# A change to a kernel

A Trainium2 kernel in raw Bass. Each change is traced through the code before it is run; then its result is given, and at the end why.

## The inputs

From the reference program:

~~~python
D_MODEL = 2048
BATCH = 1
SEQ = 256
DEPTH = 1
CHUNK = 64
N_MEM = 256
N_BRANCH = 3
D_CONV = D_MODEL // 2
CONV_WIDTH = 31
ATTN_HEAD_DIM = 64
D_ATTN = D_MODEL // 2
N_ATTN_HEADS = D_ATTN // ATTN_HEAD_DIM
LEFT_CHUNKS = 8
BAND = LEFT_CHUNKS + 1
MAX_REL = 256
N_MEM_HEADS = 4
D_MEM = D_MODEL // 2
MEM_HEAD_DIM = D_MEM // N_MEM_HEADS
D_FF = ((8 * D_MODEL // 3 + 255) // 256) * 256
FFN_CONV_WIDTH = 3
D_IN = 2 * D_CONV + 3 * D_ATTN + D_MEM + N_BRANCH * D_MODEL
SPLITS = (2 * D_CONV, 2 * D_CONV + 3 * D_ATTN, 2 * D_CONV + 3 * D_ATTN + D_MEM)
EPS = 1e-6
NEG_INF = -1e30
HEAD_DIM = 64
N_MIXERS = 4
HEADS_PER_MIXER = 8
GROUP_WIDTH = HEADS_PER_MIXER * HEAD_DIM
MIX_WIDTH = N_MIXERS * GROUP_WIDTH
N_HEADS_TOTAL = N_MIXERS * HEADS_PER_MIXER
SCALE = HEAD_DIM ** -0.5
REL_BUCKETS = 32
REL_MAX_DIST = 2048
DILATED_CONFIGS = ((128, 1), (512, 4), (2048, 16))
SWA_WINDOW = 128
SWA_KV_HEADS = 2
MOBA_BLOCK = 256
MOBA_TOPK = 3
NSA_KV_HEADS = 2
NSA_CMP_BLOCK = 32
def setup_inputs(seed=0):
    out = dict(first_inputs(seed))
    for name, value in second_inputs(seed + 1).items():
        if name != "x":
            out[name + "_2"] = value
    return out
def setup_inputs(seed=0):
    import zlib
    import numpy as np
    out = dict(_drawn_inputs(seed))
    spreads = {}
    factors = {'mem_norm_g': 7.987,
     'gate_b': 2.787,
     'conv_b': 2.804,
     'conv_ln_b': 5.496,
     'rel_bias': 4.691,
     'ffn_conv_b': 2.709,
     'norm1_g_2': 8.0,
     'norm2_g_2': 3.362,
     'nsa_pe_k_2': 8.0,
     'nsa_cmp_w1_k_2': 2.932,
     'nsa_cmp_w2_k_2': 2.779,
     'sinks_2': 64.0,
     'mix_norm_g_2': 8.0,
     'final_g_2': 7.968}
    for name, (base, spread) in spreads.items():
        noise = np.random.default_rng([zlib.crc32(name.encode()), seed]).standard_normal(out[name].shape)
        drawn = base * np.exp(spread * noise) if base else spread * noise
        out[name] = __import__('jax').numpy.asarray(drawn.astype(out[name].dtype))
    for name, factor in factors.items():
        out[name] = (out[name] * factor).astype(out[name].dtype)
    return out
~~~

## The kernel

This version passes the check below. Parts that the changes do not touch are left out, as marked.

~~~python
from contextlib import ExitStack, contextmanager
import numpy as np
import concourse.bass as bass
from concourse import mybir
F32 = mybir.dt.float32
F32R = mybir.dt.float32r
U32 = mybir.dt.uint32
ALU = mybir.AluOpType
ACT = mybir.ActivationFunctionType
AX = mybir.AxisListType
P = 128
S = 256
D = 2048
DC = D // P
HALF = D // 2
HC = HALF // P
# ... lines 17 to 19 left out
FC = DFF // P
G1 = FC // 4
# ... lines 22 to 25 left out
RAW = 4
SPL = 4
AHEAD = SPL - 1
POOLC = 75
SCRATCH = 2048
POOL_AT = SCRATCH + 128
# ... lines 32 to 38 left out
    for _, n, who in PHASES:
# ... lines 40 to 46 left out
BASE = {}
_at = 0
for _name, _n, _ in PHASES:
    BASE[_name] = _at
# ... lines 51 to 92 left out
class Tile:
    def __init__(self, k, i=None, n=0, body=None):
        self.k, self.i, self.n, self.body = k, i, n, k if body is None else body
    def __add__(self, m):
        return Tile(self.k + m, self.i, self.n, self.body)
    def plus(self, value, slope):
        return value if self.i is None else value + slope * self.i
    def count(self):
        return self.plus(self.k + 1, self.n)
    def emptied(self, who):
        if self.i is None:
            return OWN[:max(self.k + 1, 0)].count(who)
        each = OWN[self.body:self.body + self.n].count(who)
        if each == 0:
            return OWN[:self.k + 1 + self.n].count(who)
        return OWN[:self.k + 1 + self.n].count(who) - each + each * self.i
class Tally:
    def __init__(self, sem):
        self.sem, self.n, self.i, self.per = sem, 0, None, 0
# ... lines 112 to 123 left out
def wait(eng, sem, value):
    if not isinstance(value, int) or value > 0:
        eng.wait_ge(sem, value)
# ... lines 127 to 172 left out
    out, at = [], 0
    for kind, _, c in SECOND:
        out.append(at)
        at = at if (kind == "quad" and c < 3) or (kind == "three" and c < 2) else 1 - at
# ... lines 177 to 201 left out
NORMS = [("mem", 16), ("x", 16), ("lnmean", 8), ("lnvar", 8), ("ffn", 16), ("final", 16),
         ("norm1", 16), ("mixb", 4), ("mixd", 4), ("mixa", 4), ("mixc", 4), ("norm2", 16), ("final2", 16)]
NORM_AT = {n: k for k, (n, _) in enumerate(NORMS)}
# ... lines 205 to 212 left out
for _name, _ in NORMS:
# ... lines 214 to 217 left out
SPLITS = [("mem", 16), ("x", 16), ("oa", 8), ("om", 8), ("cv", 8), ("merged", 16), ("ffn", 16),
          ("norm1", 16), ("mixb", 4), ("mixd", 4), ("mixa", 4), ("mixc", 4), ("norm2", 16)]
SPLIT_AT, _at = {}, 0
for _name, _n in SPLITS:
    SPLIT_AT[_name] = (_at, _n)
# ... lines 223 to 230 stand in the diff
          cmpmask_d, tab_d, sinks_d, rbias_d, router_d, gd_d, w2_d, pe_d, grp_d, tri_d, out, fbias_d):
    with ExitStack() as ctx:
# ... lines 233 to 236 left out
        def sem(name):
            return ctx.enter_context(nc.semaphore(name))
        pool = sb("pool", [P, POOLC, S])
        xw_hi = nc.alloc_sbuf_tensor_at("xw_hi", [P, DC, P], F32R, offset=POOL_AT + 16 * 1024)
# ... lines 241 to 246 stand in the diff
        a_both = sb("a_both", [P, 2, DC, S], F32R)
        a_hi, a_lo = a_both[:, 0, :, :], a_both[:, 1, :, :]
        h_hi = sb("h_hi", [P, 4, S], F32R)
        h_lo = sb("h_lo", [P, 4, S], F32R)
# ... lines 251 to 254 left out
        rstd = sb("rstd", [P, S])
        var = sb("var", [P, S])
        mod = sb("mod", [P, 96])
# ... lines 258 to 263 left out
        psT = ps("psT", [P, 2, 1024])
# ... lines 265 to 271 left out
        landed = [sem(f"tile_landed{s}") for s in range(RAW)]
        hi_done, lo_done, used = sem("tile_hi_done"), sem("tile_lo_done"), sem("tile_multiplied")
        emptied = {"A": sem("sums_emptied_act"), "D": sem("sums_emptied_dve")}
        L = {n: sem(f"loaded_{n}") for n in
             ("par", "par_mem", "mem0", "mem1", "mem2", "mem3", "x", "x_again", "ident", "tables", "sinks", "cmp", "gd", "router", "crow")}
        names = ["ones_set", "squares_ready", "sums_part", "variance_ready", "std_ready", "normed_ready",
# ... lines 278 to 286 left out
                 "expert_turned", "expert_down", "group_out", "group_added", "rows_hi", "rows_lo",
# ... lines 288 to 297 stand in the diff
            at, width = PCOL[name]
            if j is None:
                return par[:, at:at + width]
            return par[:, at + j:at + j + n] if isinstance(j, int) else par[:, bass.ds(j + at, n)]
        def chunks(a, n):
            return pool[:, a:a + n, :]
        def flat(a, n):
            return pool[:, a:a + n, :].rearrange("p c s -> p (c s)")
        X, MEMX, KM, VM = 0, 16, 32, 40
        QM, Q, CV = 48, 56, 64
        K, V = 16, 24
        SQ = 64
        SQLN = 48
        WHOLE = 56
# ... lines 312 to 320 stand in the diff
        GELU = 64
# ... lines 322 to 325 left out
        GDRAW, RRAW = 60, 60
# ... lines 327 to 332 stand in the diff
        _cols = [0]
# ... lines 334 to 340 left out
        zero = col(1)
# ... lines 342 to 358 left out
        def _(sp):
            def load_tile(t):
                wait(sp, lo_done, (t + -RAW).count())
                sp.dma_start(raw[:, t.k % RAW, :], tiles[t.k if t.i is None else t.i * t.n + t.k])\
                    .then_inc(landed[t.k % RAW], 16)
# ... lines 364 to 381 left out
            def load_tiles(first, end):
                with sp.Fori(0, (end - first) // 4) as i:
                    for k in range(4):
                        load_tile(Tile(first + k, i, 4))
            def load_piece(k, p):
                sp.dma_start(raw[:, k, 512 * p:512 * p + 512], tiles[k, :, 512 * p:512 * p + 512])\
                    .then_inc(pieces_landed[k][p], 16)
            for g in range(4):
                sp.dma_start(chunks(MEMX + 4 * g, 4), mem_d[:, 4 * g:4 * g + 4, :]).then_inc(L[f"mem{g}"], 16)
                load_piece(0, g)
            for p in range(4):
# ... lines 393 to 399 stand in the diff
                    sp.wait_ge(W["masks_set"], 1)
                for u in local_ticks(n - 6, 0, len(LOCAL_UNITS)) + local_ticks(n - 6, 1, len(LOCAL_UNITS)):
                    load_bias(LOCAL_UNITS, u, 4, SC1)
# ... lines 403 to 429 stand in the diff
                    if u == 0:
                        sp.wait_ge(W["bias_rows_stored"], 16)
                    load_bias(SECOND_UNITS, u, 20, SC2)
            sp.wait_ge(W["group_ids"], 1)
            group = [sp.value_load(idx_big[0:1, 0:1], min_val=0, max_val=3)]
            t = BASE["moe"]
            wait(sp, lo_done, t - RAW + 1)
# ... lines 437 to 443 stand in the diff
                    t = Tile(at + k)
                    if t.k == BASE["moe"]:
                        continue
                    wait(sp, lo_done, (t + -RAW).count())
                    sp.dma_start(raw[:, t.k % RAW, :], tiles[group[s] * 48 + (BASE["moe"] + 12 * j + 4 * part + k)])\
                        .then_inc(landed[t.k % RAW], 16)
# ... lines 450 to 463 left out
        def _(act):
# ... lines 465 to 524 left out
            def last_square(name, c, src, sq):
                if c == 0:
                    act.wait_ge(W["lanes_added"], 3 * RUN.index(name) + 2)
                nc.scalar.activation(pool[:, sq + 4 + c, :], pool[:, src + 12 + c, :], ACT.Square)\
                    .then_inc(W["last_squares"], 1)
            def gain_square(g, c):
                if c == 0 and g > 1:
                    act.wait_ge(W["gain_lanes"], g - 1)
                ins = nc.scalar.activation(pool[:, GAIN_SQ + 4 * (g % 2) + c, :], pool[:, H + 4 * g + c, :], ACT.Square,
                                           scale=pc("final_norm_g", 4 * g + c))
                if g == 3:
                    ins.then_inc(W["gain_last_squares"], 1)
                elif c == 3:
# ... lines 538 to 545 stand in the diff
                for c in range(DC):
                    pair_waits(name, c)
                    nc.scalar.activation(a_hi[:, c, :], pool[:, src + c, :], ACT.Identity, bias=bias[:, c:c + 1])\
                        .then_inc(W["act_hi_ready"], 1)
            def std(name):
                act.wait_ge(W["variance_ready"], NORM_AT[name] + 1)
                nc.scalar.activation(var[:, :], var[:, :], ACT.Sqrt).then_inc(W["std_ready"], 1)
            def hi(name, src, dst, bias=None, pre=None, part=None):
                for c in range(SPLIT_AT[name][1]) if part is None else part:
                    if pre:
                        act.wait_ge(W["normed_ready"], PRE_AT[pre] + c + 1)
                    nc.scalar.activation(a_hi[:, dst + c, :], one(name, src, c), ACT.Identity,
                                         bias=zero if bias is None else bias[:, c:c + 1])\
# ... lines 559 to 587 left out
            def mem_hi(g):
                for c in range(4 * g, 4 * g + 4):
                    nc.scalar.activation(a_hi[:, c, :], pool[:, MEMX + c, :], ACT.Identity, bias=zero,
                                         scale=pc("mem_norm_g", c)).then_inc(W["act_hi_ready"], 1)
# ... lines 592 to 607 left out
            for k in range(HC):
# ... lines 609 to 619 left out
                if k == 4:
                    act.wait_ge(L["x"], 16)
                if 4 <= k < 7:
                    group_squares("x", k - 4, X, SQ)
                if k == 7:
# ... lines 625 to 630 stand in the diff
            hi("x", X, 0, pre="x", part=range(12, 16))
            linear("qm", HC, QM, 1.0 / 16)
# ... lines 633 to 636 left out
            with act.Fori(0, HC // 4) as i:
                for k in range(4):
# ... lines 639 to 641 left out
                    nc.scalar.activation(pool[:, bass.ds(i * 4 + (K + k), 1), :], src, ACT.Identity, bias=zero,
                                         scale=upper_half)
                    nc.scalar.activation(pool[:, bass.ds(i * 4 + (KM + k), 1), :], src, ACT.Identity, bias=zero,
                                         scale=lower_half).then_inc(W["lower_copied"], 1)
# ... lines 646 to 658 left out
            def gate_sigmoid(n):
                t = Tile(BASE["gates"] + n)
                act.wait_ge(emptied["D"], t.emptied("D"))
                nc.scalar.activation(pool[:, gate_slot(n), :], pool[:, gate_slot(n), :], ACT.Sigmoid,
                                     bias=pc("gate_b", n)).then_inc(W["gate_done"], 1)
# ... lines 664 to 697 left out
            for k in range(HC):
                lower_pair("ym", k)
                if k == 1:
                    std("lnvar")
                    for c in range(HC):
                        act.wait_ge(W["normed_ready"], PRE_AT["lnvar"] + c + 1)
                        nc.scalar.activation(cv[:, c, :], cv[:, c, :], ACT.Silu,
                                             bias=pc("ln_b", c)).then_inc(W["cv_silu"], 1)
# ... lines 706 to 714 left out
            for k in range(4, HC):
                act.wait_ge(W["merged_ready"], HC + k + 1)
                if k == 4:
                    act.wait_ge(used, BASE["wo"])
                hi("merged", B1, -8, part=range(2 * k, 2 * k + 2))
            nc.scalar.activation(warm_root, zero, ACT.Sqrt)
            for k in range(DC):
                split(Tile(BASE["wo"] + k) + AHEAD)
                act.wait_ge(emptied["D"], OWN[:BASE["wo"] + k + 1].count("D"))
                if k >= 12:
                    last_square("ffn", k - 12, H, SQ)
                elif k % 4 == 3:
# ... lines 727 to 735 stand in the diff
                nc.scalar.activation(us[:, k, 2:2 + S], psT[:, (t + k).k % 2, S:2 * S], ACT.Copy).then_inc(W["ffn_lower"], 1)
            def up_last_tap(t, k, g, half):
                f = 8 * g + (4 * half + k)
                act.wait_ge(emptied["D"], (t + k).emptied("D"))
                nc.scalar.activation(pool[:, YS + k, :], us[:, k, 2:2 + S], ACT.Identity, scale=pc("fconv_w", 2 * 88 + f),
                                     bias=pc("fconv_b", f)).then_inc(W["ffn_y"], 1)
            def up_silu(k, g, half):
                act.wait_ge(W["taps_done"], 8 * g + (4 * half + k + 1))
                nc.scalar.activation(pool[:, YS + k, :], pool[:, YS + k, :], ACT.Silu).then_inc(W["silu_done"], 1)
            def hidden_hi(t, g):
                act.wait_ge(W["pairs_read"], 4 * g + 6)
                act.wait_ge(used, t.count())
                nc.scalar.activation(h_hi[:, :, :], chunks(HF, 4), ACT.Copy).then_inc(W["hidden_hi"], 1)
            def ffn_groups():
                b = BASE["ffn"]
                for n in range(8):
# ... lines 752 to 758 stand in the diff
                def ffn_group(i, b8, last):
                    for n in range(12):
# ... lines 761 to 763 left out
                        if last and n == 11:
                            act.wait_ge(W["pairs_read"], 4 * G1 + 1)
# ... lines 766 to 788 left out
                for k in range(4):
# ... lines 790 to 800 left out
                    for c in range(4):
                        if c < 3:
                            act.wait_ge(W["tail_chunk"], c + 1)
                        else:
# ... lines 805 to 812 stand in the diff
                .then_inc(W["std_ready"], 1)
# ... lines 814 to 816 left out
            hi_shifted("norm1", PRE, mod[:, 0:16])
# ... lines 818 to 820 left out
            act.wait_ge(L["gd"], 16)
# ... lines 822 to 842 left out
            for n, (kind, dest, x) in enumerate(SECOND):
# ... lines 844 to 870 left out
                elif kind == "rows":
                    act.wait_ge(used, t.count())
                    sums = psT[:, SLOT2[n], 0:S]
                    if dest - K2 in SECOND_KEYS:
                        nc.scalar.activation(pool[:, dest, :], sums, ACT.Identity, bias=zero, scale=upper_half)
                        nc.scalar.activation(pool[:, SECOND_KEYS[dest - K2], :], sums, ACT.Identity, bias=zero,
                                             scale=lower_half).then_inc(emptied["A"], 1)
# ... lines 878 to 888 left out
            for g in range(4):
# ... lines 890 to 892 left out
                for c in range(4 * g, 4 * g + 4):
# ... lines 894 to 899 left out
                    nc.scalar.activation(pool[:, PRE + c, :], pool[:, H + c, :], ACT.Identity, bias=zero,
                                         scale=scale2[:, c:c + 1]).then_inc(W["pre_ready"], 1)
# ... lines 902 to 913 left out
            t = Tile(BASE["moe"])
# ... lines 915 to 921 stand in the diff
                                     ACT.Copy).then_inc(W["expert_hi"] if p < 3 else hi_done, 1)
# ... lines 923 to 1052 left out
        def _(pe):
            def idle_products(n, into=None):
                for _ in range(n):
                    nc.tensor.matmul(psS[:, 1, 0:P] if into is None else into, ones[:, :], ones[:, :],
                                     start=True, stop=True)
            def begin(t):
                pe.wait_ge(lo_done, t.count())
                for who in "AD":
                    wait(pe, emptied[who], (t + -2).emptied(who))
            def three(ps_out, w, x_hi, x_lo, k, first, last):
                slot = w.k % SPL
                wh, wl = w_hi[:, slot, k * P:k * P + P], w_lo[:, slot, k * P:k * P + P]
                nc.tensor.matmul(ps_out, wh, x_hi, start=first, stop=False)
                nc.tensor.matmul(ps_out, wh, x_lo, start=False, stop=False)
                return nc.tensor.matmul(ps_out, wl, x_hi, start=False, stop=last)
            def chunk_split(name, k):
                if name:
                    pe.wait_ge(W["act_lo_ready"], SPLIT_AT[name][0] + k + 1)
# ... lines 1071 to 1080 left out
            def long_product(t, k, at=0):
                dst = psT[:, t.k % 2, 0:2 * S].rearrange("p (h s) -> p h s", h=2)
                nc.tensor.matmul(dst, w_hi[:, t.k % SPL, k * P:k * P + P], a_both[:, :, (k + at) % DC, :],
                                 start=k == 0, stop=False)
# ... lines 1085 to 1093 stand in the diff
                        last = short_product(t, x, at)
                last.then_inc(used, 1)
            def wide_half(t, half, fresh=None, at=0, done=None):
                if half == 0:
                    begin(t)
# ... lines 1099 to 1204 left out
            def run_last(name, c, sq, into=psN):
                pe.wait_ge(W["last_squares"], 4 * RUN.index(name) + c + 1)
                last = nc.tensor.matmul(into, ones[:, :], pool[:, sq + 4 + c, :], start=False,
                                        stop=c == 3 and name not in ("final", "final2"))
                if c == 3 and name != "final2":
                    last.then_inc(W["sums_part"], 3)
# ... lines 1211 to 1236 left out
                                last = nc.tensor.matmul(dst[:, 0:NCMP], q, keys_c[unit["half"]], start=True, stop=True)
# ... lines 1238 to 1352 left out
            with pe.Fori(0, 2) as i:
                for k in range(4):
                    wide_twos(Tile(BASE["wo"] + 4 + k, i, 4), 8)
            for k in range(4):
                wide_twos(Tile(BASE["wo"] + 12 + k), 8)
                if k == 1:
# ... lines 1359 to 1379 stand in the diff
                    for k in range(4):
                        wide_twos(t + k)
# ... lines 1382 to 1807 left out
        def _(dve):
# ... lines 1809 to 1811 left out
            def lo(t):
                if t.i is None and t.k >= NT:
                    return
                dve.wait_ge(hi_done, t.count())
                nc.vector.tensor_tensor(w_lo[:, t.k % SPL, :], raw[:, t.k % RAW, :],
                                        w_hi[:, t.k % SPL, :].bitcast(F32), ALU.subtract).then_inc(lo_done, 1)
# ... lines 1818 to 1825 left out
            def root(name, width, src=psN):
# ... lines 1827 to 1831 left out
                nc.vector.reciprocal(rstd[:, :], var[:, :]).then_inc(W["rstd_ready"], 1)
                dve.wait_ge(W["rstd_ready"], ROOT_AT[name] + 1)
            def root_both():
                dve.wait_ge(W["gain_sums"], 1)
                nc.vector.tensor_scalar(var[:, :], psN, 1.0 / D, EPS, ALU.mult, ALU.add)\
                    .then_inc(W["variance_ready"], 1)
                dve.wait_ge(W["variance_ready"], NORM_AT["final"] + 1)
                nc.vector.scalar_tensor_tensor(pool[:, VAR2, :], var[:, :], EPS * D, psM, ALU.mult, ALU.add)\
                    .then_inc(W["variance_ready"], 1)
# ... lines 1841 to 1854 stand in the diff
                        continue
                    dve.wait_ge(W["act_hi_ready"], SPLIT_AT[name][0] + 2 * p + 2)
                    nc.vector.tensor_tensor(a_lo[:, 2 * p:2 * p + 2, :], chunks(src + 2 * p, 2),
                                            a_hi[:, 2 * p:2 * p + 2, :].bitcast(F32), ALU.subtract)\
                        .then_inc(W["act_lo_ready"], 2)
            def normed(name, src, dst, gain, part=None):
                for c in range(dict(NORMS)[name]) if part is None else part:
                    nc.vector.scalar_tensor_tensor(one(name, dst, c), one(name, src, c), gain[:, c:c + 1],
                                                   rstd[:, :], ALU.mult, ALU.mult).then_inc(W["normed_ready"], 1)
# ... lines 1864 to 1957 left out
                    nc.vector.tensor_copy(pool[:, KM + k, :], psT[:, t.k % 2, 0:S]).then_inc(emptied["D"], 1)
# ... lines 1959 to 1985 left out
                    nc.vector.tensor_copy(rcol, psP[:, 0:2]).then_inc(W["rstd_columns_copied"], 1)
# ... lines 1987 to 1990 left out
            for k in range(1, 4):
                lo(Tile(BASE["vm"] + k) + AHEAD)
                normed("x", X, X, pc("mix_norm_g"), range(6 * k - 6, min(6 * k, DC)))
            for k in range(4):
                lo(Tile(BASE["vm"] + 4 + k) + AHEAD)
                if k:
                    act_lo("x", X, 0, part=range(4 * k - 4, 4 * k))
# ... lines 1998 to 2014 stand in the diff
            with dve.Fori(0, HC // 4) as i:
                for k in range(4):
                    t = Tile(BASE["k"] + k, i, 4)
                    lo(t + AHEAD)
                    dve.wait_ge(W["lower_copied"], i * 4 + (2 * HC + k + 1))
# ... lines 2020 to 2025 left out
            for n in range(2 * HC):
# ... lines 2027 to 2030 left out
                glu = pool[:, GLU + n % 4, :]
                nc.vector.tensor_tensor(glu, psT[:, t.k % 2, 0:S], glu, ALU.add).then_inc(emptied["D"], 1)
# ... lines 2033 to 2063 left out
                    nc.vector.tensor_tensor(gate, psT[:, t.k % 2, 0:S], gate, ALU.add).then_inc(emptied["D"], 1)
# ... lines 2065 to 2075 left out
                    nc.vector.tensor_tensor(whole, halves[:, :, 0, :], whole, ALU.add).then_inc(emptied["D"], 1)
# ... lines 2077 to 2088 left out
            nc.vector.tensor_scalar(rstd[:, :], psN, 1.0 / HALF, None, ALU.mult).then_inc(W["variance_ready"], 1)
# ... lines 2090 to 2101 left out
            for k in range(HC):
                gated("yc", B0, B1, [k])
                if 2 <= k <= 5:
# ... lines 2105 to 2142 stand in the diff
                f = 8 * g + (4 * half + k)
                dve.wait_ge(W["ffn_y"], 8 * g + (4 * half + k + 1))
                y = pool[:, YS + k, :]
                link(nc.vector.scalar_tensor_tensor(y, us[:, k, 1:1 + S], pc("fconv_w", 88 + f), y, ALU.mult, ALU.add))
# ... lines 2147 to 2155 left out
                nc.vector.tensor_tensor(a, psT[:, (t + k).k % 2, :], a, ALU.add).then_inc(emptied["D"], 1)
            def hidden_lo(g):
                dve.wait_ge(W["hidden_hi"], g + 1)
                nc.vector.tensor_tensor(h_lo[:, :, :], chunks(HF, 4), h_hi[:, :, :].bitcast(F32), ALU.subtract)\
                    .then_inc(W["hidden_lo"], 1)
                dve.wait_ge(W["hidden_lo"], g + 1)
# ... lines 2162 to 2179 stand in the diff
                            elif n <= 4:
# ... lines 2181 to 2206 left out
                ffn_group(G1 - 2, Tile(b + 8 + 12 * (G1 - 2)), True)
                up_taps(3, G1 - 1, 1)
                up_pair(3, G1 - 1, 1)
                dve.wait_ge(W["hidden_hi"], G1)
# ... lines 2211 to 2217 stand in the diff
                link(nc.vector.tensor_tensor(gain1[:, :], scale1[:, :], pc("final_norm_g"), ALU.mult))
# ... lines 2219 to 2223 left out
                for k in range(4):
# ... lines 2225 to 2242 left out
                    for g in (2, 3) if k == 3 else (k,):
                        ins = nc.vector.tensor_tensor(chunks(PRE + 4 * g, 4), chunks(H + 4 * g, 4),
                                                      gain1[:, 4 * g:4 * g + 4].unsqueeze(2).to_broadcast([P, 4, S]),
# ... lines 2246 to 2252 stand in the diff
            lo(Tile(BASE["two"] + 2))
            dve.wait_ge(W["gd_hi"], 1)
            hl = h_lo[:, :, :].rearrange("p c s -> p (c s)")
            hh = h_hi[:, :, :].rearrange("p c s -> p (c s)").bitcast(F32)
            nc.vector.tensor_tensor(hl[:, 0:384], flat(GDRAW, 2)[:, 0:384], hh[:, 0:384], ALU.subtract)\
                .then_inc(W["gd_lo"], 1)
            def cmp_in(r):
                wait(dve, W["cmp_lo"], r)
                src = pool[:, V2 + 8 if r else K2 + 9, :]
                into = flat(KP, 2)[:, 0:480].rearrange("p (c n) -> p c n", c=DC)
                for j in range(2):
                    rows = src[64 * j:64 * j + 64, :].rearrange("p (m c q) -> p q c m", c=8, q=2)
# ... lines 2265 to 2280 left out
                nc.vector.tensor_copy(c_x, psT[0:2 * NCMP, SLOT2[n], 0:P]).then_inc(emptied["D"], 1)
# ... lines 2282 to 2618 left out
        def _(pl):
# ... lines 2620 to 2644 left out
            def lanes(name, sq, lane):
                LANES["lanes_added"] = name
                for g in range(3):
                    pl.wait_ge(W["squares_ready"], SQ_AT[name] + g + 1)
                    lane_group(g, sq, lane, "lanes_added")
            pl.dma_start(sinks, sinks_d.partition_broadcast(P)).then_inc(L["sinks"], 16)
            pl.dma_start(rb, rbias_d.partition_broadcast(P)).then_inc(L["sinks"], 16)
            pl.dma_start(grp, grp_d[:, 0:NE]).then_inc(L["sinks"], 16)
            pl.dma_start(iota, grp_d[:, NE:2 * NE]).then_inc(L["sinks"], 16)
# ... lines 2654 to 2659 stand in the diff
                nc.gpsimd.memset(pool[0:64, SC1[2] + 2 * slot, 64:P], NEG)
# ... lines 2661 to 2664 left out
            for c in range(1, HC):
                pl.wait_ge(W["conv_done"], c + 1)
                wait(pl, W["conv_lane"], c - 1)
                nc.gpsimd.tensor_tensor(var[:, :], cv[:, 0, :] if c == 1 else var[:, :], cv[:, c, :], ALU.add)\
                    .then_inc(W["conv_lane"], 1)
            at = SQ_AT["lnvar"]
            for g in range(2):
                pl.wait_ge(W["squares_ready"], at + g + 1)
# ... lines 2673 to 2675 left out
            nc.gpsimd.tensor_tensor(pool[:, SQLN, :], pool[:, SQLN, :], pool[:, SQLN + 4, :], ALU.add)\
# ... lines 2677 to 2686 stand in the diff
            pl.dma_start(flat(Q2 + 3, 2)[0:32, :], maskrow_d).then_inc(L["tables"], 16)
            pl.wait_ge(W["hidden_lo"], G1)
            pl.dma_start(flat(28, 1)[:, 0:64], w2_d[0]).then_inc(L["cmp"], 16)
            pl.dma_start(flat(28, 1)[:, 64:P], w2_d[0]).then_inc(L["cmp"], 16)
            pl.dma_start(flat(28, 1)[:, P:P + 64], w2_d[1]).then_inc(L["cmp"], 16)
            for j in range(2):
                pl.dma_start(flat(29, 1)[64 * j:64 * j + 64, 0:64], pe_d).then_inc(L["cmp"], 16)
# ... lines 2694 to 2762 left out
    ca, cg, q, k, qm, gates = t[0:8], t[8:16], t[16:24], t[24:32], t[40:48], np.concatenate([t[80:96], t[48:80]])
# ... lines 2764 to 2767 left out
    part = [two[:, o[n]:o[n + 1]] for n in range(17)]
# ... lines 2769 to 2793 left out
    out["ada_tiles"] = a["ada_w_2"][0].T.reshape(96, P, 2048)
# ... lines 2795 to 2829 left out
~~~

## The check

Each version is built for the chip and then run in the instruction-level simulator with its race detector on. The run must end, and the outputs must be finite and agree with the reference within bounds. A version can fail by a data race, a semaphore race, a deadlock, NaN or inf, wrong values, a read of memory that it has not written, or a refusal by the build. The simulator fills memory that was never written with NaN and refuses most reads of bytes that still belong to an earlier tile.

## Change 1, to the kernel above

~~~diff
--- before.py
+++ after.py
@@ -223,8 +223,10 @@
     _at += _n
 def split_end(name):
     return sum(SPLIT_AT[name])
-ADA_FIRST = 6
+ADA_HEAD = 13
 ADA_EACH = 9
+ADA_LAST = 2
+ADA_LANDED = [16 * (ADA_HEAD - ADA_HEAD // 2), 16 * (ADA_HEAD // 2), 0]
 def ada_place(k):
     return None if k % 4 == 3 else k - k // 4
 def build(nc, tiles, ada_tiles, x_d, mem_d, params_d, crow_d, rel_rev, onehot_d, maskrow_d, ident_d,
@@ -241,6 +243,8 @@
         xw_lo = nc.alloc_sbuf_tensor_at("xw_lo", [P, DC, P], F32R, offset=POOL_AT + 24 * 1024)
         ident_r = nc.alloc_sbuf_tensor_at("ident_r", [P, P], F32R, offset=POOL_AT + 48 * 1024)
         pt_r = nc.alloc_sbuf_tensor_at("pt_r", [P, 3, S], F32R, offset=POOL_AT + 71 * 1024)
+        u_hi = nc.alloc_sbuf_tensor_at("u_hi", [P, DC, S], F32R, offset=POOL_AT + 16 * 1024)
+        u_lo = nc.alloc_sbuf_tensor_at("u_lo", [P, DC // 2, S], F32R, offset=POOL_AT + 52 * 1024)
         raw = sb("raw", [P, RAW, 2048])
         w_hi = sb("w_hi", [P, SPL, 2048], F32R)
         w_lo = sb("w_lo", [P, SPL, 2048], F32R)
@@ -288,10 +292,10 @@
                  "gate_lower", "gate_whole", "up_lower", "scattered", "scatter_added", "output_stored", "final_ready", "masks_set", "c_act",
                  "mean_sums", "lanes_added", "ffn_lower", "ffn_y", "gates_half", "lower_copied", "lower_pairs", "gated_product", "gate_done", "glu_done", "wo_added", "pool_step", "last_squares", "gain_squares", "gain_lanes",
                  "gain_last_squares", "gain_sums", "rstd_ready", "normed_pairs", "tail_chunk",
-                 "carried", "pre_ready", "rstd_columns", "rstd_columns_copied", "conv_lane", "centred_lane", "first_hi", "first_lo"]
+                 "carried", "pre_ready", "rstd_columns", "rstd_columns_copied", "conv_lane", "centred_lane", "first_hi", "first_lo",
+                 "raw_hi", "raw_lo"]
         W = {n: sem(n) for n in names}
-        pieces_landed = [[sem(f"first_piece{k}_{p}") for p in range(4)] for k in range(2)]
-        expert_piece = [sem(f"expert_piece{p}") for p in range(3)]
+        pieces_landed = [[sem(f"piece{k}_{p}_landed") for p in range(4)] for k in range(2)]
         bias_landed = [sem(f"bias_landed{i}") for i in range(2)]
         ada_landed = [sem(f"ada_landed{i}") for i in range(3)]
         def pc(name, j=None, n=1):
@@ -312,9 +316,10 @@
         GLU = 44
         B0, B1, B2 = 0, 16, 32
         H = 32
-        ADA, CROW = (0, 8, 62), 52
-        US, YS, HF = 20, 25, 48
-        LANE, GAIN_SQ, FINAL_LANE, GAIN_LANE = 72, 62, 70, 71
+        ADA, CROW = (0, 8, 16), 52
+        ADA_EARLY, CROW_EARLY = (24, 64), 16
+        US, YS, HF = 62, 67, 48
+        LANE, GAIN_SQ, FINAL_LANE, GAIN_LANE = 72, 16, 71, 74
         VAR2, RSTD2 = 16, 17
         PRE = 0
         KP, SQM, GSIG, RSIG = 30, 24, 62, 63
@@ -327,6 +332,8 @@
         slots = flat(CV, 11)[:, 0:(HC + 1) * (S + PAD)].rearrange("p (c s) -> p c s", c=HC + 1)
         hp = slots[:, 1:HC + 1, :]
         cv = slots[:, 0:HC, 0:S]
+        def raw_low(c):
+            return u_lo[:, c, :] if c < 8 else (h_hi if c < 12 else h_lo)[:, c % 4, :]
         def one(name, src, c):
             return cv[:, c, :] if name in ("cv", "lnvar") else pool[:, src + c, :]
         us = flat(US, 5)[:, 0:4 * (S + 2)].rearrange("p (c s) -> p c s", c=4)
@@ -393,7 +400,19 @@
                 load_piece(1, p)
             for k in range(2, 4):
                 load_tile(Tile(k))
-            load_tiles(4, BASE["glu"] + 4)
+            load_tiles(4, 16)
+            for n in range(16, 32):
+                load_tile(Tile(n))
+                j = n - 17
+                if j == 0:
+                    sp.wait_ge(W["act_lo_ready"], split_end("mem"))
+                    sp.wait_ge(W["last_squares"], 4)
+                if j == 1:
+                    sp.wait_ge(W["variance_ready"], NORM_AT["x"] + 1)
+                if 0 <= j < ADA_HEAD:
+                    wait(sp, W["ada_done"], j - 1)
+                    sp.dma_start(flat(ADA_EARLY[j % 2], 8), ada_tiles[j]).then_inc(ada_landed[j % 2], 16)
+            load_tiles(32, BASE["glu"] + 4)
             for n in range(4, 24):
                 load_tile(Tile(BASE["glu"] + n))
                 if n == 6:
@@ -403,27 +422,26 @@
             load_tiles(BASE["gates"] + 8, BASE["ffn"] + 4)
             def load_ada(j, slot, i=None):
                 if i is None:
-                    wait(sp, W["ada_done"], j - 2)
+                    sp.wait_ge(W["ada_done"], ADA_HEAD + j - 2)
                 else:
-                    sp.wait_ge(W["ada_done"], i * ADA_EACH + (j - 2))
-                sp.dma_start(flat(ADA[slot], 8), ada_tiles[j if i is None else i * ADA_EACH + j])\
+                    sp.wait_ge(W["ada_done"], i * ADA_EACH + (ADA_HEAD + j - 2))
+                sp.dma_start(flat(ADA[slot], 8), ada_tiles[ADA_HEAD + j if i is None else i * ADA_EACH + (ADA_HEAD + j)])\
                     .then_inc(ada_landed[slot], 16)
-            sp.wait_ge(W["act_lo_ready"], split_end("ffn"))
             f0 = BASE["ffn"]
             for f in range(4, 12):
                 load_tile(Tile(f0 + f))
-                load_ada(f - 4, (f - 4) % 3)
-            def ffn_loads(t, i, end):
+                if f == 8:
+                    sp.wait_ge(W["act_lo_ready"], split_end("ffn"))
+                if f > 9:
+                    load_ada(f - 10, f - 10)
+            with sp.Fori(0, G1 - 2) as i:
                 for k in range(12):
-                    load_tile(t + k)
+                    load_tile(Tile(f0 + 12 + k, i, 12))
                     if ada_place(k) is not None:
-                        n = ada_place(k)
-                        if end is None or 8 + n + ADA_EACH * end < 96:
-                            j = 8 + n + (0 if end is None else ADA_EACH * end)
-                            load_ada(j, j % 3, i)
-            with sp.Fori(0, G1 - 2) as i:
-                ffn_loads(Tile(f0 + 12, i, 12), i, None)
-            ffn_loads(Tile(f0 + 12 * (G1 - 1)), None, G1 - 2)
+                        j = ADA_LAST + ada_place(k)
+                        load_ada(j, j % 3, i)
+            for k in range(12):
+                load_tile(Tile(f0 + 12 * (G1 - 1) + k))
             for n in range(len(SECOND)):
                 load_tile(Tile(BASE["two"] + n))
                 for u in ticks_at(n - 6, 0, N_UNITS) + ticks_at(n - 6, 1, N_UNITS):
@@ -437,7 +455,7 @@
             for p in range(4):
                 sp.dma_start(raw[:, t % RAW, 512 * p:512 * p + 512],
                              tiles[group[0] * 48 + t][:, 512 * p:512 * p + 512])\
-                    .then_inc(expert_piece[p] if p < 3 else landed[t % RAW], 16)
+                    .then_inc(pieces_landed[0][p] if p < 3 else landed[t % RAW], 16)
             def load_expert(at, e, part):
                 s, j = EXPERTS[e]
                 for k in range(4):
@@ -538,8 +556,8 @@
                     ins.then_inc(W["gain_squares"], 1)
             def pair_waits(name, c):
                 act.wait_ge(W["normed_pairs"], 8 * FAST.index(name) + c // 2 + 1)
-            def hi_pairs(name, src):
-                for c in range(0, DC, 2):
+            def hi_pairs(name, src, part):
+                for c in part:
                     pair_waits(name, c)
                     nc.scalar.activation(a_hi[:, c:c + 2, :], chunks(src + c, 2), ACT.Copy).then_inc(W["act_hi_ready"], 2)
             def hi_shifted(name, src, bias):
@@ -625,6 +643,8 @@
                     for c in range(4):
                         last_square("x", c, X, SQ)
             std("x")
+            act.wait_ge(L["crow"], 16)
+            nc.scalar.activation(flat(CROW_EARLY, 8), flat(CROW_EARLY, 8), ACT.Silu).then_inc(W["c_act"], 1)
             act.wait_ge(W["rstd_columns_copied"], 1)
             token_major("vm", VM, then=("x", X), scale=rcol)
             act.wait_ge(used, BASE["qm"])
@@ -727,9 +747,11 @@
                     group_squares("ffn", k // 4, H, SQ)
                 nc.scalar.activation(pool[:, PRE + k, :], pool[:, H + k, :], ACT.Identity, bias=zero,
                                      scale=pc("ffn_norm_g", k)).then_inc(W["pre_ready"], 1)
+                if k == 0:
+                    act.wait_ge(W["act_lo_ready"], split_end("merged"))
+                nc.scalar.activation(u_hi[:, k, :], pool[:, H + k, :], ACT.Identity, bias=zero,
+                                     scale=pc("ffn_norm_g", k)).then_inc(W["raw_hi"], 1)
             std("ffn")
-            act.wait_ge(used, BASE["ffn"])
-            hi_pairs("ffn", PRE)
             def up_lower(t, k, g, half):
                 act.wait_ge(W["pairs_read"], 4 * g + (2 * half + k // 2 + 1))
                 act.wait_ge(used, (t + k).count())
@@ -752,7 +774,15 @@
                     half, k = n // 4, n % 4
                     t = Tile(b + 4 * half)
                     split(t + k + AHEAD)
-                    up_lower(t, k, 0, half)
+                    if n == 0:
+                        act.wait_ge(used, BASE["ffn"])
+                    if n < 4:
+                        hi_pairs("ffn", PRE, (4 * n, 4 * n + 2))
+                    else:
+                        up_lower(t, k, 0, half)
+                    if n == 7:
+                        act.wait_ge(L["crow"], 32)
+                        nc.scalar.activation(flat(CROW, 8), flat(CROW, 8), ACT.Silu).then_inc(W["c_act"], 1)
                     if n in (2, 4, 6):
                         up_silu((n - 1) % 4, 0, (n - 1) // 4)
                     up_last_tap(t, k, 0, half)
@@ -805,8 +835,6 @@
                             act.wait_ge(emptied["D"], OWN[:b + 12 * G1].count("D"))
                         last_square("final", c, H, US)
                         gain_square(3, c)
-            act.wait_ge(L["crow"], 16)
-            nc.scalar.activation(flat(CROW, 8), flat(CROW, 8), ACT.Silu).then_inc(W["c_act"], 1)
             ffn_groups()
             act.wait_ge(W["variance_ready"], NORM_AT["norm1"] + 1)
             nc.scalar.activation(pool[:, VAR2, :], pool[:, VAR2, :], ACT.Sqrt, bias=zero, scale=1.0 / D)\
@@ -915,7 +943,7 @@
             wait(act, used, (t + -SPL).count())
             for p in range(4):
                 if p < 3:
-                    act.wait_ge(expert_piece[p], 16)
+                    act.wait_ge(pieces_landed[0][p], 32)
                 else:
                     act.wait_ge(landed[t.k % RAW], 16 * (t.k // RAW + (t.k % RAW > 1)))
                 nc.scalar.activation(w_hi[:, t.k % SPL, 512 * p:512 * p + 512], raw[:, t.k % RAW, 512 * p:512 * p + 512],
@@ -1085,9 +1113,10 @@
             def short_product(t, k, at=0):
                 return nc.tensor.matmul(psT[:, t.k % 2, 0:S], w_lo[:, t.k % SPL, k * P:k * P + P],
                                         a_hi[:, (k + at) % DC, :], start=False, stop=k == DC - 1)
-            def wide_twos(t, at=0):
+            def wide_twos(t, at=0, fresh=None):
                 begin(t)
                 for k in range(0, DC, 2):
+                    chunk_split(fresh, k + 1)
                     for x in (k, k + 1):
                         long_product(t, x, at)
                     for x in (k, k + 1):
@@ -1359,21 +1388,20 @@
                     run_lane("ffn", LANE)
                 if k:
                     run_last("ffn", k - 1, SQ)
-            run_last("ffn", 3, SQ)
-            idle_products(14)
             def ffn_groups():
                 b = BASE["ffn"]
-                begin(Tile(b))
-                begin(Tile(b + 1))
-                for k in range(DC):
-                    chunk_split("ffn", k)
-                    for m in range(2):
-                        long_product(Tile(b + m), k)
-                    for m in range(2):
-                        last = short_product(Tile(b + m), k)
-                        if k == DC - 1:
-                            last.then_inc(used, 1)
-                for k in range(2, 8):
+                for m in range(4):
+                    t = Tile(b + m)
+                    begin(t)
+                    for k in range(DC):
+                        if m == 0:
+                            pe.wait_ge(W["raw_lo"], k + 1)
+                        last = three(psT[:, t.k % 2, 0:S], t, u_hi[:, k, :], raw_low(k), k, k == 0, k == DC - 1)
+                        if m == 0 and k == 6:
+                            run_last("ffn", 3, SQ)
+                    last.then_inc(used, 1)
+                wide_twos(Tile(b + 4), fresh="ffn")
+                for k in range(5, 8):
                     wide_twos(Tile(b + k))
                 with pe.Fori(0, G1 - 1) as i:
                     t = Tile(b + 8, i, 12)
@@ -1841,14 +1869,14 @@
                 dve.wait_ge(W["std_ready"], NORM_AT["final"])
                 nc.vector.reciprocal(pool[:, RSTD2, :], pool[:, VAR2, :]).then_inc(W["rstd_ready"], 1)
                 dve.wait_ge(W["rstd_ready"], ROOT_AT["norm1"] + 1)
-            def by_pairs(name, src, rows, bias=None):
+            def by_pairs(name, src, rows, bias=None, part=range(8)):
                 def scaled(p):
                     pair = chunks(src + 2 * p, 2)
                     nc.vector.tensor_tensor(pair, pair, rows.unsqueeze(1).to_broadcast([P, 2, S]), ALU.mult)\
                         .then_inc(W["normed_pairs"], 1)
-                scaled(0)
-                for p in range(8):
-                    if p < 7:
+                scaled(part[0])
+                for p in part:
+                    if p < part[-1]:
                         scaled(p + 1)
                     if bias is not None:
                         act_lo(name, src, 0, bias=bias, part=range(2 * p, 2 * p + 2))
@@ -1998,17 +2026,24 @@
             act_lo("x", X, 0, part=range(12, 16))
             def join(src, dst, scale):
                 nc.vector.scalar_tensor_tensor(dst, src, scale, dst, ALU.mult, ALU.add).then_inc(emptied["D"], 1)
-            def joined(name, at, dest, scale):
-                with dve.Fori(0, HC // 4) as i:
-                    for k in range(4):
-                        t = Tile(BASE[name] + k, i, 4)
-                        lo(t + AHEAD)
-                        dve.wait_ge(W["lower_copied"], i * 4 + (at + k + 1))
-                        join(psT[:, t.k % 2, 0:S], pool[:, bass.ds(i * 4 + (dest + k), 1), :], scale)
-            joined("qm", 0, QM, 1.0 / 16)
+            def early_ada(j):
+                dve.wait_ge(ada_landed[j % 2], 16 * (j // 2 + 1))
+                buf = flat(ADA_EARLY[j % 2], 8)
+                nc.vector.tensor_tensor_reduce(out=buf, in0=buf, in1=flat(CROW_EARLY, 8), scale=1.0, scalar=0.0,
+                                               op0=ALU.mult, op1=ALU.add, accum_out=mod[:, j:j + 1])\
+                    .then_inc(W["ada_done"], 1)
+            dve.wait_ge(W["c_act"], 1)
+            for n in range(HC):
+                t = Tile(BASE["qm"] + n)
+                lo(t + AHEAD)
+                dve.wait_ge(W["lower_copied"], n + 1)
+                join(psT[:, t.k % 2, 0:S], pool[:, QM + n, :], 1.0 / 16)
+                early_ada(n)
             for n in range(HC):
                 t = Tile(BASE["q"] + n)
                 lo(t + AHEAD)
+                if n < ADA_HEAD - HC:
+                    early_ada(HC + n)
                 dve.wait_ge(W["lower_copied"], HC + n + 1)
                 join(psT[:, t.k % 2, 0:S], pool[:, Q + n, :], 1.0 / 8)
                 attend(MEM_UNITS, 0, SC1, QM, mem_ticks(n, 1, 8))
@@ -2105,38 +2140,41 @@
                     act_lo("merged", B1, 8, part=range(2 * k - 4, 2 * k - 2))
             act_lo("merged", B1, -8, part=range(8, DC))
             dve.wait_ge(L["x_again"], 16)
-            with dve.Fori(0, DC // 4) as i:
-                for k in range(4):
-                    t = Tile(BASE["wo"] + k, i, 4)
-                    dve.wait_ge(used, t.count())
-                    h = pool[:, bass.ds(4 * i + (H + k), 1), :]
-                    nc.vector.tensor_tensor(h, psT[:, t.k % 2, S:2 * S], h, ALU.add).then_inc(W["wo_added"], 1)
-                    dve.wait_ge(W["wo_added"], i * 4 + (k + 1))
-                    nc.vector.tensor_tensor(h, psT[:, t.k % 2, 0:S], h, ALU.add).then_inc(emptied["D"], 1)
+            for k in range(DC):
+                t = Tile(BASE["wo"] + k)
+                dve.wait_ge(used, t.count())
+                h = pool[:, H + k, :]
+                nc.vector.tensor_tensor(h, psT[:, t.k % 2, S:2 * S], h, ALU.add).then_inc(W["wo_added"], 1)
+                dve.wait_ge(W["wo_added"], k + 1)
+                nc.vector.tensor_tensor(h, psT[:, t.k % 2, 0:S], h, ALU.add).then_inc(emptied["D"], 1)
+                if k < DC - 1:
                     lo(t + AHEAD)
+                dve.wait_ge(W["raw_hi"], k + 1)
+                nc.vector.scalar_tensor_tensor(raw_low(k), h, pc("ffn_norm_g", k), u_hi[:, k, :].bitcast(F32),
+                                               ALU.mult, ALU.subtract).then_inc(W["raw_lo"], 1)
+            lo(Tile(BASE["ffn"] + 2))
             dve.wait_ge(emptied["D"], OWN[:BASE["ffn"]].count("D"))
             root("ffn", D)
             dve.wait_ge(W["pre_ready"], 16)
-            by_pairs("ffn", PRE, rstd[:, :])
             nc.vector.memset(us[:, :, 0:2], 0.0).then_inc(W["pairs_read"], 2)
-            def ada_dot(n, i=None):
+            def ada_dot(n, i):
                 slot = n % 3
-                if i is None:
-                    dve.wait_ge(ada_landed[slot], 16 * (n // 3 + 1))
-                else:
-                    dve.wait_ge(ada_landed[slot], i * (16 * ADA_EACH // 3) + 16 * ((ADA_FIRST + n) // 3 + 1))
+                dve.wait_ge(ada_landed[slot], i * (16 * ADA_EACH // 3) + (ADA_LANDED[slot] + 16 * (n // 3 + 1)))
                 buf = flat(ADA[slot], 8)
                 nc.vector.tensor_tensor_reduce(out=buf, in0=buf, in1=flat(CROW, 8), scale=1.0, scalar=0.0,
                                                op0=ALU.mult, op1=ALU.add, accum_out=ada_acc[:, n:n + 1])\
                     .then_inc(W["ada_done"], 1)
-            def ada_keep(n, i=None):
-                dve.wait_ge(W["ada_done"], n if i is None else i * ADA_EACH + (ADA_FIRST + n))
-                dst = mod[:, 0:n] if i is None else \
-                    mod[:, i * ADA_EACH + ADA_FIRST:i * ADA_EACH + ADA_FIRST + n] if isinstance(i, int) else \
-                    mod[:, bass.ds(i * ADA_EACH + ADA_FIRST, n)]
+            def ada_keep(n, i):
+                dve.wait_ge(W["ada_done"], i * ADA_EACH + (ADA_HEAD + n))
+                at = i * ADA_EACH + ADA_HEAD
+                dst = mod[:, at:at + n] if isinstance(i, int) else mod[:, bass.ds(at, n)]
                 link(nc.vector.tensor_copy(dst, ada_acc[:, 0:n]))
+            def up_scaled(t, k):
+                dve.wait_ge(used, (t + k).count())
+                nc.vector.tensor_tensor(us[:, k, 2:2 + S], psT[:, (t + k).k % 2, 0:S], rstd[:, :], ALU.mult)\
+                    .then_inc(emptied["D"], 1)
             def up_add(t, k, g, half):
-                dve.wait_ge(W["ffn_lower"], 8 * g + (4 * half + k + 1))
+                dve.wait_ge(W["ffn_lower"], 8 * g + (4 * half + k - 3))
                 u = us[:, k, 2:2 + S]
                 nc.vector.tensor_tensor(u, psT[:, (t + k).k % 2, 0:S], u, ALU.add).then_inc(emptied["D"], 1)
             def up_taps(k, g, half):
@@ -2162,18 +2200,21 @@
             def ffn_groups():
                 b = BASE["ffn"]
                 for n in range(8):
-                    if n >= 8 - ADA_FIRST:
-                        ada_dot(n - (8 - ADA_FIRST))
+                    if n < 4:
+                        by_pairs("ffn", PRE, rstd[:, :], part=range(2 * n, 2 * n + 2))
                     if n:
                         up_taps((n - 1) % 4, 0, (n - 1) // 4)
                     if n in (3, 5, 7):
                         up_pair((n - 2) % 4, 0, (n - 2) // 4)
                     lo(Tile(b + n) + AHEAD)
-                    up_add(Tile(b + 4 * (n // 4)), n % 4, 0, n // 4)
-                ada_keep(ADA_FIRST)
+                    if n < 4:
+                        up_scaled(Tile(b), n)
+                    else:
+                        up_add(Tile(b + 4), n % 4, 0, 1)
+                dve.wait_ge(W["c_act"], 2)
                 def ffn_group(i, t, last):
                         for n in range(12):
-                            if ada_place(n) is not None:
+                            if ada_place(n) is not None and (not last or ada_place(n) < ADA_LAST):
                                 ada_dot(ada_place(n), i)
                             if n == 0:
                                 up_taps(3, i, 1)
@@ -2211,7 +2252,7 @@
                 nc.vector.tensor_tensor(h_lo[:, 3, :], pool[:, HF + 3, :], h_hi[:, 3, :].bitcast(F32), ALU.subtract)\
                     .then_inc(W["hidden_lo"], 1)
                 lo(Tile(b + 12 * G1 - 5) + AHEAD)
-                ada_keep(ADA_EACH, G1 - 2)
+                ada_keep(ADA_LAST, G1 - 2)
                 link(nc.vector.tensor_tensor(mod[:, :], mod[:, :], pc("ada_b"), ALU.add))
                 nc.vector.scalar_tensor_tensor(scale1[:, :], mod[:, 16:32], 1.0, pc("norm1_g"), ALU.add, ALU.mult)
                 link(nc.vector.scalar_tensor_tensor(scale2[:, :], mod[:, 64:80], 1.0, pc("norm2_g"), ALU.add, ALU.mult))
@@ -2246,7 +2287,6 @@
                                                       ALU.mult)
                 link(ins)
                 lo(Tile(b + 12 * G1 - 2) + AHEAD)
-            dve.wait_ge(W["c_act"], 1)
             ffn_groups()
             root_both()
             by_pairs("norm1", PRE, pool[:, RSTD2, :], bias=mod[:, 0:16])
@@ -2654,6 +2694,9 @@
             pl.dma_start(cm_add, cmpmask_d[:, 0:2 * NCMP]).then_inc(L["sinks"], 16)
             pl.dma_start(cm_mul, cmpmask_d[:, 2 * NCMP:4 * NCMP]).then_inc(L["sinks"], 16)
             lanes("mem", SQ, LANE)
+            pl.wait_ge(W["act_lo_ready"], split_end("mem"))
+            pl.wait_ge(W["last_squares"], 4)
+            pl.dma_start(flat(CROW_EARLY, 8), crow_d.partition_broadcast(P)).then_inc(L["crow"], 16)
             lanes("x", SQ, LANE)
             pl.wait_ge(W["act_lo_ready"], split_end("x"))
             for slot in range(2):
@@ -2677,10 +2720,10 @@
                 .then_inc(W["centred_lane"], 1)
             pl.wait_ge(W["merged_ready"], HC)
             pl.dma_start(chunks(H, DC), x_d).then_inc(L["x_again"], 16)
-            pl.wait_ge(W["act_lo_ready"], split_end("merged"))
+            lanes("ffn", SQ, LANE)
+            pl.wait_ge(used, BASE["ffn"] + 4)
             pl.dma_start(flat(GDRAW, 2)[:, 0:384], gd_d).then_inc(L["gd"], 16)
             pl.dma_start(flat(CROW, 8), crow_d.partition_broadcast(P)).then_inc(L["crow"], 16)
-            lanes("ffn", SQ, LANE)
             pl.wait_ge(W["ada_done"], 96)
             pl.dma_start(flat(Q2, 1)[0:32, 0:32], tab_d).then_inc(L["tables"], 16)
             pl.dma_start(flat(Q2 + 1, 2)[0:32, :], onehot_d).then_inc(L["tables"], 16)
~~~

### Trace

1. Hunks in order.
- Constants: ADA_HEAD 13, ADA_LAST 2, ADA_LANDED [112, 96, 0].
- `u_hi` over pool columns 16..31, `u_lo` over 52..59.
- Semaphores `raw_hi`, `raw_lo`; `expert_piece` folded into `pieces_landed`.
- Columns: ADA 0/8/16, ADA_EARLY 24/64, CROW_EARLY 16, US 62..66, YS 67..70, GAIN_SQ 16..23, FINAL_LANE 71, GAIN_LANE 74.
- `raw_low`: u_lo, h_hi, h_lo.
- SP: tiles 16..31 unrolled with 13 early ada loads; later ada loads renumbered.
- ACT: early crow Silu, `u_hi` writes, `hi_pairs` by part, second crow Silu at n=7.
- PE: first four ffn tiles use `u_hi`/`raw_low`; `wide_twos` takes `fresh`.
- DVE: `early_ada`, unrolled wo with `raw_lo`, `up_scaled`, `ffn_lower` wait lowered by 4, shorter last group.
- Pool: two crow DMAs, the second after `used` BASE["ffn"]+4.

2. Ada totals. D_FF is 5632, FC 44, G1 11. Head 13, plus 9 trips of 9, plus 2, gives 96. Early slots take j=0,2,..,12 (7 loads, 112) and j=1,..,11 (6 loads, 96), which is ADA_LANDED. In the loop, 9i is divisible by 3, so the slot is n%3. Trip 0, n=0: slot 0 wants 128. Middle trip i=4, n=4: slot 1 wants 192+96+32=320, and tile 40 is slot 1's 14th main load (1,4,..,40): 96+224=320. Last, i=9, n=1: slot 1 wants 432+96+16=544; tile 82 is the 28th, 96+448=544. `ada_keep(2, 9)` writes mod 94:96. The counts agree.

3. Is the early pipeline deadlocked? vm ends at 16, qm is 16..23, q 24..31. SP at n=17+j loads tile 17+j, then waits `ada_done` j-1, that is, early_ada(j-2). DVE issues that after `lo` of 16+(j-2)+3 = 17+j, already loaded. First trip j=2: tile 19, lo(19), early_ada(0). Last j=12: tile 29, lo(29), then early_ada(10) in q n=2. No cycle. Landing wait 16*(j//2+1) is right per slot, and a buffer is reloaded only after its reader's increment.

4. Can the early crow stop Pool? Pool waits for act_lo of mem and `last_squares` 4 before lanes("x"). If "mem" were not first in RUN, this would hang. `last_square` waits `lanes_added` at 3*RUN.index+2, and lanes("mem") is Pool's first, so mem is index 0 and its four squares need no x lane. ACT asks for crow 16 after std("x"), and DVE asks c_act 1 before qm. Neither is needed earlier.

5. Early buffers against old contents. Columns 16..31 hold MEMX, read by ACT squares, mem_hi and act_lo. Both writers wait for act_lo's end and the last squares. Columns 64..71 hold x squares; j=1 waits `variance_ready` of x, after the sums.
Later contents: ACT writes K (16..23). Each K tile's PE `begin` waits for the q join two tiles before, hence q's join 6 for the first; DVE, a strict FIFO by the Trainium skill's PSUM page, issued early_ada(12) before it. V (24..31) comes later.
Do SC1 or pt_r (71..73) clash during memory attention? SC1 also serves LOCAL_UNITS while K, V and cv (64..74) are live, so it lies outside both ranges. If pt_r served that shared `attend`, it would sit on cv as well, so it appears to belong to the second half. Where the conv pads are cleared is left out; if that came during qm it would touch 64..71.

6. `u_hi` on 16..31 covers merged B1. ACT at k=0 waits `act_lo_ready` of merged, the last printed reader. `u_lo` on 52..59: the earlier version sent crow there after the same merged wait, so those bytes are dead then. DVE's `raw_low` write waits `raw_hi`, which follows `emptied` for this h, so its read of h is also ordered after the write. PE waits `raw_lo` k+1 before chunk k. Value: (h*g) minus u_hi; the operands are all SBUF and legal for VectorE.
No earlier readers of h_hi and h_lo are printed; hidden_hi of the ffn writes h_hi only after `used` passes later ffn tiles, and hidden_lo writes h_lo after it.

7. First PE tiles. Tile b: begin needs lo(b), issued at wo k=13. At k==6 PE waits the fourth last square; ACT makes it at wo k=15, which needs DVE's wo 15, which needs only wo products. Then sums_part, root, std proceed. By linearity, three(W, g*h) times rstd in `up_scaled` equals the normed product. Tile b+2 waits emptied of b: up_scaled(0). DVE n=0 first runs by_pairs on pairs 0 and 1, with ACT's `hi_pairs("ffn", PRE, (0, 2))`; ACT had waited only for wo's reads. ACT n=1 follows up_last_tap(0), which needs up_scaled(0). ACT n=2 runs hi_pairs before up_silu(1), and DVE n=2 runs by_pairs before up_taps(1). No circular wait. At n=3 the pairs are 6 and 7, all 16 chunks done. `wide_twos(Tile(b+4), fresh="ffn")` waits for k+2 chunks, matching increments of 2.

8. `ffn_lower`: ACT's first increment is at n=4. up_add g=0 half=1 k=0 wants 1, k=3 wants 4; g=1 k=0 wants 5, its fifth. Consistent.

9. Main ada loads. Slots 0 and 1 overwrite PRE; SP waits act_lo of ffn at f=8 and loads them at f=10, 11. That act_lo ends at DVE n=3, needing lo(b+5) and earlier tiles, already loaded. Does slot 2 (16..23) overwrite `u_hi` under PE? SP's tile b+12 waits lo(b+8), issued at DVE n=5, after up_scaled(3) waited `used` b+4. The four reading tiles are complete. Trip i, place p waits ada_done 13+9i+p, tile 9i+p-1, the slot's last user. DVE reaches it with tiles already loaded.

10. Second crow: Pool waits `used` b+4, so u_lo is read out; semaphore 32 is unambiguous since 16 was consumed long before. ACT n=7 raises c_act to 2; DVE asks after its own n=7, which ACT does not need beyond up_add. Fine.

11. US/YS on 62..70 replace ffn squares (64..71). The memset and up_scaled follow root("ffn"), so squares are consumed. In the tail, final squares are at 62..69, lane 71, gain squares 16..23, lane 74. Slot 2's last tile is 80, done in trip 8. VAR2 (16) is written after `gain_sums`. Do the tables at Q2 collide with US? In the old layout they were sent on ada_done 96 alone, while 62..71 was about to hold gain squares and lanes, so they likely lie in other columns, freed by ada_done 96. Columns 28, 29 wait hidden_lo.

12. Expert pieces: the first use reaches 16, the second 32, and ACT waits 32. Nothing ambiguous.

13. Weighing: no fault follows from printed lines. The riskiest new access is ada slot 2's DMA onto `u_hi`, closed by `wait(sp, lo_done, (t + -RAW).count())` behind up_scaled's `used` wait. Remaining doubt is the unprinted conv-pad clear and earlier users of h_hi/h_lo, where a race would be the likely form. Forecast: it passes.

Verdict before the run: it passes the check (chance of passing: 77 in 100).

### Result

The version passed the check. It also gave the right result on a Trainium2 chip.

## Why change 1 passed

A near version failed with a data race:

~~~text
RaceCondition: Single-core race (core 0)
WRITE(pool) without proper synchronization with prior op READ(u_lo_54) which is PE instruction #5147, but this WRITE is only synchronized with PE instructions through #5088.
Prior Instruction I-10015 :  PE Matmult out=[dt.float32@psT_set+1024:[[2048, 128], [1, 256]]] in=[dt.float32r@u_lo_54_set+2560:[[3072, 128], [1, 256]], dt.float32r@w_hi_set+3328:[[8192, 128], [1, 128]]] start_tensor_calc=False stop_tensor_calc=False tile_size=(128, 128) tile_position=(0, 0) 
Current Instruction I-20221 : DVE Memset out=[dt.float32@pool_set+15872:[[19200, 128], [258, 4], [1, 2]]] mode=Const constant=0  update:S[pairs_read]+=2
~~~

From that version to this one:

~~~diff
--- before.py
+++ after.py
@@ -245,5 +245,5 @@
         pt_r = nc.alloc_sbuf_tensor_at("pt_r", [P, 3, S], F32R, offset=POOL_AT + 71 * 1024)
         u_hi = nc.alloc_sbuf_tensor_at("u_hi", [P, DC, S], F32R, offset=POOL_AT + 16 * 1024)
-        u_lo = nc.alloc_sbuf_tensor_at("u_lo", [P, DC - 4, S], F32R, offset=POOL_AT + 52 * 1024)
+        u_lo = nc.alloc_sbuf_tensor_at("u_lo", [P, DC // 2, S], F32R, offset=POOL_AT + 52 * 1024)
         raw = sb("raw", [P, RAW, 2048])
         w_hi = sb("w_hi", [P, SPL, 2048], F32R)
@@ -334,5 +334,5 @@
         cv = slots[:, 0:HC, 0:S]
         def raw_low(c):
-            return u_lo[:, c, :] if c < DC - 4 else h_lo[:, c - (DC - 4), :]
+            return u_lo[:, c, :] if c < 8 else (h_hi if c < 12 else h_lo)[:, c % 4, :]
         def one(name, src, c):
             return cv[:, c, :] if name in ("cv", "lnvar") else pool[:, src + c, :]
~~~

The tightest place is the pool memory around the up-projection buffer, which the raw low halves must not reach. `u_lo` starts at pool column 52, and `US` is now 62. In `ffn_groups` PE issues `run_last("ffn", 3, SQ)` inside the first tile, after chunk 6. `root("ffn", D)` lets DVE go on from those sums (its lines are left out), so `nc.vector.memset(us[:, :, 0:2], 0.0)` is not ordered after the products that follow, chunks 7 to 15 of that tile and the next three tiles.

The near version had 12 columns in `u_lo`, 52..63. The message shows it: the read `u_lo_54_set+2560` is 2560/256 = chunk 10, column 62, and the write `pool_set+15872` is 15872/256 = column 62. The memset was ordered only through PE #5088, while the read is #5147. The gap of 59 fits #5088 as that last square product: 27 products remain in the first tile (chunks 7 to 15, three each), and the read is the 32nd of the next tile, the second product of chunk 10.

Here `u_lo` has `DC // 2` = 8 columns, 52..59, and `raw_low` puts chunks 8..11 in `h_hi` and 12..15 in `h_lo`. The memset, whose four pairs of elements lie in columns 62 to 65, meets no late PE read. The rule, that a write needs an order after earlier reads of the same bytes, comes from the message; the layout is code. Before this change `US` was 20 and no `u_lo` existed.

The trace in hindsight. The forecast was right, but step 1's "52..59" was never set against `US` 62, the near version's fault; step 11 compared US only with squares and tables, and step 13 named a different access as riskiest.

Step 7 is false where it says DVE's wo 15 "needs only wo products": in DVE order it also follows `dve.wait_ge(W["raw_hi"], k + 1)` at k=14, value 15, and `lo` of ffn tile b+1, which waits `hi_done`. No cycle follows. Step 5's "Each K tile's PE `begin` waits for the q join two tiles before" holds only for the first two K tiles; from the third on, `begin` waits for a K tile's join, which comes later still, so its conclusion stands.

Steps 3 (tile bases), 4 (`RUN`), 5 (SC1, `pt_r`, conv pads), 6 (earlier `h_hi`/`h_lo` readers), 7 and 11 (`root`) and 11 (Q2) rested on left-out lines or guesses. The simulator pass shows no race there in that run; the chip run gave the right result.

To carry over. When a new buffer is laid over a pool and a neighbour is moved in the same change, compare both column ranges, and check which reads the writer's wait really covers when the signal is sent from the middle of a tile's products.
